# A change to a kernel

A Trainium2 kernel in Tile for eight cores. Each change is traced through the code before it is run; then its result is given, and at the end why.

## The inputs

From the reference program:

~~~python
D_MODEL = 1024
BATCH = 1
SEQ = 256
DEPTH = 2
D_MIX = D_MODEL
MLSTM_HEADS = 4
MLSTM_DQK = D_MODEL // 8
MLSTM_DV = D_MODEL // 8
MLSTM_WIDTH = MLSTM_HEADS * MLSTM_DV
CONV_WIDTH = D_MIX - MLSTM_WIDTH
CONV_K = 3
CHUNK = 64
N_GROUPS = 4
EXPERTS_PER_GROUP = 4
TOP_K = 2
D_EXPERT = D_MODEL // 2
ALPHA = (2 * DEPTH) ** 0.25
BETA = (8 * DEPTH) ** -0.25
LN_EPS = 1e-5
IN_SIZES = (MLSTM_HEADS * MLSTM_DQK, MLSTM_HEADS * MLSTM_DQK, MLSTM_WIDTH, MLSTM_WIDTH,
            MLSTM_HEADS, MLSTM_HEADS, CONV_WIDTH, CONV_WIDTH, CONV_WIDTH)
D_IN = sum(IN_SIZES)
kernel_name = 'hybrid_mlstm_shortconv_hiermoe_deepnorm_adaln'
_drawn_inputs = setup_float32
def setup_float32(seed: int = 0) -> dict:
    key = jax.random.key(0)
    ks = jax.random.split(key, 24)
    nrm = jax.random.normal
    H = MLSTM_HEADS
    G, E, F = N_GROUPS, EXPERTS_PER_GROUP, D_EXPERT
    x = nrm(ks[0], (BATCH, SEQ, D_MODEL), jnp.float32)
    c = nrm(ks[1], (BATCH, D_MODEL), jnp.float32)
    w_ada = nrm(ks[2], (DEPTH, D_MODEL, 6 * D_MODEL)) * (0.2 * D_MODEL ** -0.5)
    b_ada = 0.02 * nrm(ks[3], (DEPTH, 6 * D_MODEL))
    w_in = nrm(ks[4], (DEPTH, D_MODEL, D_IN)) * D_MODEL ** -0.5
    b_i = 0.1 * nrm(ks[5], (DEPTH, H))
    b_f = jnp.linspace(3.0, 6.0, H)[None, :] + 0.1 * nrm(ks[6], (DEPTH, H))
    b_gates = jnp.concatenate([b_i, b_f], axis=-1)
    mh_norm_w = 1.0 + 0.02 * nrm(ks[7], (DEPTH, MLSTM_WIDTH))
    w_conv = nrm(ks[8], (DEPTH, CONV_K, CONV_WIDTH)) * CONV_K ** -0.5
    w_out = nrm(ks[9], (DEPTH, D_MIX, D_MODEL)) * (BETA * D_MIX ** -0.5)
    ln1_g = 1.0 + 0.02 * nrm(ks[10], (DEPTH, D_MODEL))
    ln1_b = 0.02 * nrm(ks[11], (DEPTH, D_MODEL))
    w_grp = nrm(ks[12], (DEPTH, D_MODEL, G)) * D_MODEL ** -0.5
    b_grp = 0.01 * nrm(ks[13], (DEPTH, G))
    w_router = nrm(ks[14], (DEPTH, D_MODEL, G * E)) * D_MODEL ** -0.5
    b_router = 0.01 * nrm(ks[15], (DEPTH, G * E))
    w_gate = nrm(ks[16], (DEPTH, G, E, D_MODEL, F)) * D_MODEL ** -0.5
    w_up = nrm(ks[17], (DEPTH, G, E, D_MODEL, F)) * D_MODEL ** -0.5
    w_down = nrm(ks[18], (DEPTH, G, E, F, D_MODEL)) * (BETA * F ** -0.5)
    ln2_g = 1.0 + 0.02 * nrm(ks[19], (DEPTH, D_MODEL))
    ln2_b = 0.02 * nrm(ks[20], (DEPTH, D_MODEL))
    return {'x': x, 'c': c, 'w_ada': w_ada, 'b_ada': b_ada, 'w_in': w_in, 'b_gates': b_gates,
            'mh_norm_w': mh_norm_w, 'w_conv': w_conv, 'w_out': w_out, 'ln1_g': ln1_g,
            'ln1_b': ln1_b, 'w_grp': w_grp, 'b_grp': b_grp, 'w_router': w_router,
            'b_router': b_router, 'w_gate': w_gate, 'w_up': w_up, 'w_down': w_down,
            'ln2_g': ln2_g, 'ln2_b': ln2_b}
def setup_float32(seed=0):
    import zlib
    import numpy as np
    out = dict(_drawn_inputs(seed))
    spreads = {}
    factors = {'mh_norm_w': 8.0, 'b_grp': 23.018, 'b_router': 20.486}
    for name, (base, spread) in spreads.items():
        noise = np.random.default_rng([zlib.crc32(name.encode()), seed]).standard_normal(out[name].shape)
        drawn = base * np.exp(spread * noise) if base else spread * noise
        out[name] = jnp.asarray(drawn.astype(out[name].dtype))
    for name, factor in factors.items():
        out[name] = (out[name] * factor).astype(out[name].dtype)
    return out
def setup_inputs():
    return {k: jnp.asarray(v).astype(jnp.bfloat16) for k, v in setup_float32(0).items()}
~~~

## The kernel

This version passes the check below. Parts that the changes do not touch are left out, as marked.

~~~python
import contextlib
import numpy as np
import ml_dtypes
import concourse.bass as bass
import concourse.tile as tile
from concourse import mybir
BF = mybir.dt.bfloat16
F32 = mybir.dt.float32
H16 = mybir.dt.float16
I32 = mybir.dt.int32
ACT = mybir.ActivationFunctionType
OP = mybir.AluOpType
AX = mybir.AxisListType
GROUPS = [list(range(8))]
ALL8 = ("core_a", "core_b", "hbm")
ALPHA = 4.0 ** 0.25
EPS = 1e-5
CAP = 64
NEG = -1e30
def input_shard_spec():
    return {
        "c": (None, ALL8),
        "w_ada": (None, ALL8, None),
        "w_out": (None, ALL8, None),
        "w_gate": (None, ("core_a", "core_b"), "hbm", None, None),
        "w_up": (None, ("core_a", "core_b"), "hbm", None, None),
        "w_down": (None, ("core_a", "core_b"), "hbm", None, None),
    }
def _consts():
# ... lines 30 to 33 left out
    iota = np.tile(np.arange(CAP, dtype=np.float32)[None], (128, 1))
# ... lines 35 to 49 left out
def kernel(tc, ins, outs):
    nc = tc.nc
    class InOrder:
        def __init__(self, eng):
            self.eng = eng
        def __getattr__(self, name):
            f = getattr(self.eng, name)
            def call(*a, **k):
                r = f(*a, **k)
                return tc.keep_in_program_order(r) if hasattr(r, "ins") else r
            return call
    V, S, T, Y = (InOrder(e) for e in (nc.vector, nc.scalar, nc.tensor, nc.sync))
    P = nc.gpsimd
# ... lines 63 to 71 left out
    sb = es.enter_context(tc.sbuf_pool(name="sb", bufs=1))
    wp = es.enter_context(tc.sbuf_pool(name="wp", bufs=1))
    pp = es.enter_context(tc.psum_pool(name="pp", bufs=1))
    def bank(i, dt=F32):
        return pp.tile([128, 512 if dt == F32 else 1024], dt, name=f"bank{i}", tag=f"bank{i}")
    def after(a, b):
        tc.add_manual_dep(a.ins, b.ins.name, mybir.DependencyInfo(mybir.DependencyClass.NoSync, mybir.DependencyReason.DATA), reason="order")
    W = [dict() for _ in range(2)]
    inflight = []
    def wdma(out, in_, depth=6):
        d = Y.dma_start(out=out, in_=in_)
        if len(inflight) >= depth:
            tc.add_manual_dep(d.ins, inflight[-depth].ins.name, mybir.DependencyInfo(mybir.DependencyClass.Sync, mybir.DependencyReason.DATA), reason="few in flight")
        inflight.append(d)
    c_sb = sb.tile([128, 1], BF, name="c_sb")
    Y.dma_start(out=c_sb[:], in_=ins["c"][0, :].rearrange("(p o) -> p o", o=1))
    cb = sb.tile([128, 704], BF, name="cb")
    cf = sb.tile([128, 448], F32, name="cf")
# ... lines 90 to 92 left out
    lnc = sb.tile([64, 128], BF, name="lnc")
    x_sb = sb.tile([128, 2, 1024], BF, name="x_sb", tag="xo")
    def load_bada(l, q):
        W[l]["bada"] = wp.tile([48, 128], BF, name=f"bada{l}")
        q.dma_start(out=W[l]["bada"][:], in_=ins["b_ada"][l].rearrange("(b p) -> b p", p=128))
    def load_ada(l, part):
        d = W[l]
        if part == 0:
            d["adaA"] = wp.tile([128, 2048], BF, name=f"adaA{l}")
            n = 2 if l == 0 else 4
            w = 2048 // n
            for i in range(n):
                wdma(d["adaA"][:, w * i : w * i + w], ins["w_ada"][l, :, w * i : w * i + w])
        else:
            d["adaB"] = wp.tile([128, 4096], BF, name=f"adaB{l}", tag="adaB")
            n = 4 if l == 0 else 8
            w = 4096 // n
            for i in range(n):
                wdma(d["adaB"][:, w * i : w * i + w], ins["w_ada"][l, :, 2048 + w * i : 2048 + w * i + w])
    def ada(l, b):
        return W[l]["adaA"][:, 128 * b : 128 * b + 128] if b < 16 else W[l]["adaB"][:, 128 * (b - 16) : 128 * (b - 15)]
    def load_in(l):
        d = W[l]
        d["win"] = wp.tile([128, 8, 512], BF, name=f"win{l}", tag="win")
        src = ins["w_in"][l].rearrange("(k p) n -> p k n", p=128)
        offs = [hid * 128 + role * 2056 + 512 * j for j in range(3)] + [hid * 128 + role * 1544 + 1536]
        for j in (2, 1, 0, 3):
            for h in range(2):
                wdma(d["win"][:, 4 * h : 4 * h + 4, 128 * j : 128 * j + 128], src[:, 4 * h : 4 * h + 4, bass.ds(offs[j], 128)], 4)
            if l == 0 and j == 1:
                wdma(cf[:, 0:256], cf_d[:, 0:256])
            if l == 0 and j == 0:
                wdma(cb[:, 128:704], cb_d[:, 128:704])
    def load_gates(l, q):
        d = W[l]
        d["wg8"] = wp.tile([128, 8, 8], BF, name=f"wg8{l}")
        src = ins["w_in"][l].rearrange("(k p) n -> p k n", p=128)
        q.dma_start(out=d["wg8"][:], in_=src[:, :, 2048:2056])
        d["bg"] = wp.tile([1, 8], BF, name=f"bg{l}")
        q.dma_start(out=d["bg"][:], in_=ins["b_gates"][l : l + 1, :])
    def load_small(l, q):
        d = W[l]
        d["wnb"] = wp.tile([128, 1], BF, name=f"wnb{l}")
        q.dma_start(out=d["wnb"][:], in_=ins["mh_norm_w"][l, bass.ds(hid * 128, 128)].rearrange("(p o) -> p o", o=1))
        d["wcb"] = wp.tile([128, 3], BF, name=f"wcb{l}")
        with nc.allow_non_contiguous_dma("tiny"):
            q.dma_start(out=d["wcb"][:], in_=ins["w_conv"][l, :, bass.ds(hid * 128, 128)].rearrange("t p -> p t"))
    def load_router(l, q):
        d = W[l]
        d["wr"] = wp.tile([128, 8, 20], BF, name=f"wr{l}")
        q.dma_start(out=d["wr"][:, :, 0:4], in_=ins["w_grp"][l].rearrange("(k p) n -> p k n", p=128))
        q.dma_start(out=d["wr"][:, :, 4:20], in_=ins["w_router"][l].rearrange("(k p) n -> p k n", p=128))
        d["brb"] = wp.tile([1, 20], BF, name=f"brb{l}")
        q.dma_start(out=d["brb"][:, 0:4], in_=ins["b_grp"][l : l + 1, :])
        q.dma_start(out=d["brb"][:, 4:20], in_=ins["b_router"][l : l + 1, :])
    def load_out(l):
        d = W[l]
        d["wout"] = wp.tile([128, 1024], BF, name=f"wout{l}")
        for h in range(2):
            wdma(d["wout"][:, 512 * h : 512 * h + 512], ins["w_out"][l, :, 512 * h : 512 * h + 512])
    def load_moe(l, part):
        d = W[l]
        if part == 0:
            d["wgu"] = wp.tile([128, 2, 2, 8, 512], BF, name=f"wgu{l}")
            for e in range(2):
                for i, n in enumerate(("w_gate", "w_up")):
                    src = ins[n][l, 0, e].rearrange("(k p) f -> p k f", p=128)
                    for k in range(8):
                        wdma(d["wgu"][:, e, i, k, :], src[:, k, :])
        else:
            d["wd"] = wp.tile([128, 2, 4, 1024], BF, name=f"wd{l}", tag="wd")
            for h in range(2):
                for e in range(2):
                    src = ins["w_down"][l, 0, e].rearrange("(t p) d -> p t d", p=128)
                    for t in range(4):
                        wdma(d["wd"][:, e, t, 512 * h : 512 * h + 512], src[:, t, 512 * h : 512 * h + 512])
    Y.dma_start(out=cb[:, 0:128], in_=cb_d[:, 0:128])
    load_ada(0, 0)
    load_bada(0, Y)
    for j in range(2):
        wdma(x_sb[:, j, :], ins["x"][0, 128 * j : 128 * j + 128, :])
    S.preload_act_table_set("natural_log_exp_and_others")
    load_gates(0, Y)
    load_in(0)
    load_small(0, Y)
    load_ada(0, 1)
    selx = sb.tile([128, 2, 32], BF, name="selx")
    Y.dma_start(out=selx[:].rearrange("p j m -> p (j m)"), in_=sx_d[bass.ds(pid * 128, 128), :])
    for n, k in enumerate(("ln1_g", "ln1_b", "ln2_g", "ln2_b")):
        Y.dma_start(out=lnc[16 * n : 16 * n + 16, :], in_=ins[k][:, :].rearrange("l (k f) -> (l k) f", k=8))
    wdma(cf[:, 256:448], cf_d[:, 256:448])
    load_out(0)
    load_router(0, Y)
    load_bada(1, Y)
    load_gates(1, Y)
    load_small(1, Y)
    load_moe(0, 0)
    wd0_at = len(inflight)
    load_ada(1, 0)
    load_moe(0, 1)
    load_in(1)
    load_ada(1, 1)
    load_out(1)
    load_router(1, Y)
    load_moe(1, 0)
    load_moe(1, 1)
    eps_t = sb.tile([128, 1], F32, name="eps_t")
    V.memset(eps_t[:], EPS)
    ones_f = sb.tile([128, 128], F32, name="ones_f")
    V.memset(ones_f[:], 1.0)
    oneb = sb.tile([1, 128], BF, name="oneb")
    V.memset(oneb[:], 1.0)
    junk = sb.tile([128, 512], BF, name="junk")
    V.memset(junk[:], 0.0)
    jk = sb.tile([1, 1], F32, name="jk")
    zero = sb.tile([128, 256], F32, name="zero")
    P.memset(zero[:], 0.0)
    nones_f = sb.tile([128, 32], F32, name="nones_f")
    V.memset(nones_f[:], -1.0)
    def warm(n):
        pw_ = bank(7)
        for _ in range(n):
            T.matmul(pw_[:], lhsT=junk[:, 0:128], rhs=junk[:], start=True, stop=True)
    cnd = sb.tile([128, 3], F32, name="cnd")
    V.tensor_scalar(cnd[:, 0:1], c_sb[:], -80.0, None, op0=OP.max)
    S.activation(cnd[:, 1:2], cnd[:, 0:1], ACT.Exp, scale=-1.0)
    V.tensor_scalar(cnd[:, 1:2], cnd[:, 1:2], 1.0, None, op0=OP.add)
    V.reciprocal(cnd[:, 2:3], cnd[:, 1:2])
    cond = sb.tile([128, 1], BF, name="cond")
    V.tensor_mul(cond[:], c_sb[:], cnd[:, 2:3])
    idh = sb.tile([128, 128], H16, name="idh")
    V.tensor_copy(idh[:], idb)
    modT = [sb.tile([128, 48], F32, name=f"modT{l}") for l in range(2)]
    bT = [sb.tile([128, 48], F32, name=f"bT{l}") for l in range(2)]
    def mod_bias(l):
        pb = bank(5, BF)
        T.transpose(pb[:, 0:48], W[l]["bada"][:], idb[0:48, 0:48])
        V.tensor_copy(bT[l][:], pb[:, 0:48])
    def mod_mm(l, lo, hi, bk, part=None, copy=None):
        n = hi - lo
        pm = bank(bk)
        for b in range(lo, hi):
            T.matmul(pm[:, b - lo : b - lo + 1], lhsT=ada(l, b), rhs=cond[:], start=True, stop=True)
        if part is None:
            part = sb.tile([128, n], F32, name=f"mp{l}_{lo}")
        if copy is None:
            V.tensor_copy(part[:], pm[:, 0:n])
        return part if copy is None else pm
    def mod_ex(l, lo, hi, part):
        n = hi - lo
        allp = sb.tile([128, 8, n], F32, name=f"ma{l}_{lo}")
        with tc.collective(replica_groups=GROUPS, shared_outs=[allp[:]], sems=1) as cc:
            inc = cc.remote_dma_broadcast_einops(allp[:], part[:], remote_sem=cc.sems[0], repeat="R p f -> S p R f")
            cc.wait_inc(cc.sems[0], inc, acquire=[allp[:]])
        return allp
    def mod_sum(l, lo, hi, allp):
        V.tensor_reduce(modT[l][:, lo:hi], allp[:].rearrange("p r f -> p f r"), axis=AX.X, op=OP.add)
        V.tensor_add(modT[l][:, lo:hi], modT[l][:, lo:hi], bT[l][:, lo:hi])
    def mt(l, ty):
        return modT[l][:, 8 * ty : 8 * ty + 8]
    rowc = [sb.tile([128, 10, 8], H16, name=f"rowc{l}") for l in range(2)]
    rows = [{}, {}]
    def emit_rows(l, n, bk):
        pr = bank(bk)
        rows[l][n] = sb.tile([128, 2, 256], F32, name=f"rows{l}_{n}", tag=f"rows_{n}")
        for a in range(2):
            for h in range(2):
                for q in range(4):
                    T.matmul(pr[32 * q : 32 * q + 32, 256 * a + 128 * h : 256 * a + 128 * h + 128],
                             lhsT=rowc[l][:, 2 * n + a, 2 * q + h : 2 * q + h + 1].to_broadcast([128, 32]), rhs=idh[:],
                             start=True, stop=True, tile_position=(0, 32 * q))
        S.copy(rows[l][n][:].rearrange("p a f -> p (a f)"), pr[:])
    def row(l, i):
        return rows[l][i // 2][:, i % 2, :]
    warm(2)
    part = mod_mm(0, 0, 16, 6)
# ... lines 269 to 271 left out
    uT0 = sb.tile([128, 8, 256], H16, name="uT0", tag="uT")
# ... lines 273 to 281 left out
    sc1p = sb.tile([128, 8], F32, name="sc1p")
# ... lines 283 to 289 left out
    gl = sb.tile([128, 2, 8], F32, name="gl0")
# ... lines 291 to 296 left out
    x4 = sb.tile([128, 256], F32, name="x4_0")
    lnT = sb.tile([128, 4, 2, 8], F32, name="lnT")
    part0 = sb.tile([128, 32], F32, name="mp0")
    def setup():
        pxs = bank(5)
        for q in range(4):
            for j in range(2):
                T.matmul(pxs[32 * q : 32 * q + 32, 0:256], lhsT=selx[:, j, :], rhs=x_sb[:, j, 256 * q : 256 * q + 256],
                         start=j == 0, stop=j == 1, tile_position=(0, 32 * q))
        S.copy(x4[:], pxs[:, 0:256])
        pl = bank(6, BF)
        T.transpose(pl[:, 0:64], lnc[:], idb[0:64, 0:64])
        V.tensor_copy(lnT[:].rearrange("p n l k -> p (n l k)"), pl[:, 0:64])
        for m in range(2):
            V.tensor_copy(rowc[m][:, 3:5, :], lnT[:, 0:2, m, :])
            V.tensor_copy(rowc[m][:, 6:8, :], lnT[:, 2:4, m, :])
    def cols_mod(l):
        rc = rowc[l]
        Gc = sb.tile([128, 2, 8], F32, name=f"Gc{l}")
        V.scalar_tensor_tensor(Gc[:, 0, :], mt(l, 4), 1.0, lnT[:, 0, l, :], op0=OP.add, op1=OP.mult)
        V.scalar_tensor_tensor(Gc[:, 1, :], mt(l, 4), 1.0, lnT[:, 1, l, :], op0=OP.add, op1=OP.mult)
        V.tensor_add(Gc[:, 1, :], Gc[:, 1, :], mt(l, 3))
        V.tensor_scalar(rc[:, 0, :], mt(l, 2), 1.0, None, op0=OP.add)
        V.tensor_copy(rc[:, 1:3, :], Gc[:])
        V.tensor_scalar(rc[:, 5, :], mt(l, 5), 1.0, None, op0=OP.add)
        return Gc
    def fold(Gc, Bh, w, bias, n, nm, bk):
        wg = sb.tile([128, 8, n], F32, name=f"wf{nm}", tag=f"wf{nm}")
        nG = sb.tile([128, 8], H16, name=f"nG{nm}", tag=f"nG{nm}")
        V.tensor_scalar(nG[:], Gc, -1.0, None, op0=OP.mult)
        V.tensor_mul(wg[:], w[:], Gc.unsqueeze(2).to_broadcast([128, 8, n]))
        pr = bank(bk)
        for k in range(8):
            T.matmul(pr[0:32, 0:n], lhsT=nG[:, k : k + 1].to_broadcast([128, 32]), rhs=w[:, k, :], start=k == 0, stop=k == 7)
        for k in range(8):
            T.matmul(pr[0:32, 32 : 32 + n], lhsT=Bh[:, k : k + 1].to_broadcast([128, 32]), rhs=w[:, k, :], start=k == 0, stop=False)
        T.matmul(pr[0:32, 32 : 32 + n], lhsT=oneb[:, 0:32], rhs=bias[:], start=False, stop=True)
        rb = sb.tile([32, 2, n], F32, name=f"rb{nm}", tag=f"rb{nm}")
        V.tensor_copy(rb[:], pr[0:32, 0:64].rearrange("p (a n) -> p a n", a=2)[:, :, 0:n])
        return wg, rb
    def z_product(z, wg, n, st):
        pt = bank(1)
        uTr = sb.tile([128, 2, 128], F32, name="uTr", tag="uTr")
        for h in range(2):
            T.transpose(pt[:, 128 * h : 128 * h + 128], z[:, 128 * h : 128 * h + 128], idf)
        S.copy(uTr[:].rearrange("p h m -> p (h m)"), pt[:, 0:256])
        ms = stats(st)
        pl = bank(2)
        for h in range(2):
            for q in range(4):
                T.matmul(pl[0:32, 0:n], lhsT=uTr[:, h, 32 * q : 32 * q + 32], rhs=wg[:, 2 * q + h, :], start=h == 0 and q == 0, stop=h == 1 and q == 3)
        return pl, ms
    def finish_product(pl, ms, rb, n, o):
        lt = sb.tile([32, n], F32, name="lt", tag="lt")
        V.scalar_tensor_tensor(lt[:], rb[:, 0, :], ms[0:32, 0:1], pl[0:32, 0:n], op0=OP.mult, op1=OP.add)
        V.scalar_tensor_tensor(o, lt[:], ms[0:32, 3:4], rb[:, 1, :], op0=OP.mult, op1=OP.add)
    def token_mix(l, uT, gl, mid, mid_late):
        d = W[l]
        win = d["win"]
        mixT = sb.tile([128, 256], H16, name=f"mixT{l}")
        wcv = sb.tile([128, 3], F32, name=f"wcv{l}")
        wn = sb.tile([128, 1], F32, name=f"wn{l}")
        va = sb.tile([128, 2, 129], H16, name="va", tag="va")
        z = sb.tile([128, 258], F32, name="zc", tag="zc")
        P.memset(va[:, :, 128:129], 1.0)
        P.memset(z[:, 0:2], 0.0)
        def projT(ps, piece):
            for k in range(8):
                rhs, ov = uT(k)
                T.matmul(ov(ps), lhsT=win[:, k, 128 * piece : 128 * piece + 128], rhs=rhs, start=k == 0, stop=k == 7)
        with tc.If(pid < 4) as cmp:
            pkq, pkq2, pov, pov2, pa, pc = bank(1), bank(0), bank(2), bank(5), bank(3), bank(4)
            gs = sb.tile([128, 2, 2], F32, name="gs", tag="gs")
            gw = sb.tile([128, 2, 2], F32, name="gw", tag="gw")
            gc = sb.tile([128, 2], F32, name="gc", tag="gc")
            M = sb.tile([128, 256], F32, name="Mx", tag="Mx")
            D = sb.tile([128, 384], F32, name="Dm", tag="Dm")
            vT = sb.tile([128, 256], H16, name="vT", tag="vT")
            kq = sb.tile([128, 512], H16, name="kq", tag="kq")
            def gates_a():
                V.tensor_copy(gs[:], gl[:].rearrange("p j (t h) -> p t j h", t=2)[:, :, :, bass.ds(hid, 1)].rearrange("p t j o -> p t (j o)"))
                fp = gs[:, 1, :]
                V.scalar_tensor_tensor(gw[:, 0, :], fp, -1.0, fp, op0=OP.mult, op1=OP.max)
                S.activation(gw[:, 0, :], gw[:, 0, :], ACT.Exp, scale=-1.0)
                S.activation(gw[:, 0, :], gw[:, 0, :], ACT.Ln, bias=1.0)
                V.scalar_tensor_tensor(gw[:, 1, :], fp, 0.0, gw[:, 0, :], op0=OP.min, op1=OP.subtract)
            def gates_b():
                T.matmul(pc[:, 0:2], lhsT=incl, rhs=gw[:, 1, :], start=True, stop=False)
                T.matmul(pc[:, 1:2], lhsT=ones_f[:], rhs=gw[:, 1, 0:1], start=False, stop=True)
                V.tensor_sub(gc[:], gs[:, 0, :], pc[:, 0:2])
            def gates_c():
                for j in range(2):
                    T.matmul(pa[:, 128 * j : 128 * j + 128], lhsT=gc[:, j : j + 1].to_broadcast([128, 128]), rhs=idf, start=True, stop=True)
                V.tensor_tensor_scan(M[:], pa[:, 0:256], zero[:], 0.0, op0=OP.max, op1=OP.max)
                V.scalar_tensor_tensor(D[:, 0:256], M[:], -1.0, neg2, op0=OP.mult, op1=OP.add)
                V.scalar_tensor_tensor(D[:, 256:384], M[:, 128:256], -1.0, negm, op0=OP.mult, op1=OP.add)
            def gates_d():
                S.activation(D[:, 0:256], D[:, 0:256], ACT.Exp, bias=gc[:, 0:1])
                S.activation(D[:, 256:384], D[:, 256:384], ACT.Exp, bias=gc[:, 1:2])
            def v_copy():
                S.copy(vT[:], pov[:, 0:256])
            def k_copy():
                S.copy(kq[:, 0:256], pkq[:, 0:256])
            def q_copy():
                S.activation(kq[:, 256:512], pkq2[:, 0:256], ACT.Copy, scale=128.0 ** -0.5)
            gates_a()
            if l == 0:
                projT(pov[:, 0:256], 2)
                v_copy()
                gates_b()
                projT(pkq[:, 0:256], 1)
                k_copy()
                gates_c()
                projT(pkq2[:, 0:256], 0)
                q_copy()
                gates_d()
            else:
                gates_b()
                projT(pkq[:, 0:256], 1)
                k_copy()
                gates_c()
                projT(pkq2[:, 0:256], 0)
                q_copy()
                gates_d()
                projT(pov[:, 0:256], 2)
                V.tensor_copy(vT[:], pov[:, 0:256])
            pS = bank(3)
            T.matmul(pS[:, 0:256], lhsT=kq[:, 0:128], rhs=kq[:, 256:512], start=True, stop=True)
            T.matmul(pS[:, 256:384], lhsT=kq[:, 128:256], rhs=kq[:, 384:512], start=True, stop=True)
            pvt = bank(6, H16)
            for j in range(2):
                T.transpose(pvt[:, 128 * j : 128 * j + 128], vT[:, 128 * j : 128 * j + 128], idh[:])
            en = sb.tile([128, 2], F32, name="en", tag="en")
            mc = sb.tile([128, 2], F32, name="mc", tag="mc")
            dg = sb.tile([128, 128], F32, name="dg", tag="dg")
# ... lines 432 to 434 left out
            Pm = sb.tile([128, 384], H16, name="Pm", tag="Pm")
            V.tensor_mul(Pm[:], pS[:, 0:384], D[:])
            projT(pov2[:, 0:256], 3)
            sg = sb.tile([128, 256], F32, name="sg", tag="sg")
            V.tensor_scalar(sg[:], pov2[:, 0:256], -80.0, None, op0=OP.max)
            V.tensor_sub(mc[:], mc[:], pc[:, 0:2])
            V.tensor_scalar(mc[:], mc[:], 40.0, None, op0=OP.min)
            S.activation(sg[:], sg[:], ACT.Exp, scale=-1.0)
            S.activation(en[:], mc[:], ACT.Exp, scale=2.0)
            S.activation(sg[:], sg[:], ACT.Ln, bias=1.0)
            pn = bank(1)
            nv = pn[:, 0:258].rearrange("p (j v) -> p j v", j=2)
            T.matmul(nv[:, 0, :], lhsT=Pm[:, 0:128], rhs=va[:, 0, :], start=True, stop=True)
            T.matmul(nv[:, 1, :], lhsT=Pm[:, 128:256], rhs=va[:, 0, :], start=True, stop=False)
            T.matmul(nv[:, 1, :], lhsT=Pm[:, 256:384], rhs=va[:, 1, :], start=False, stop=True)
            mid()
            warm(2)
            dm = sb.tile([128, 2], F32, name="dm", tag="dm")
            V.tensor_copy(wn[:], d["wnb"][:])
            st = sb.tile([128, 2, 6], F32, name="hst", tag="hst")
            mv = sb.tile([128, 2, 2], F32, name="hmv", tag="hmv")
            rs = sb.tile([128, 2], F32, name="hrs", tag="hrs")
            hn = sb.tile([128, 2, 128], H16, name="hn", tag="hn")
# ... lines 458 to 461 left out
            for j in range(2):
                V.tensor_scalar(dm[:, j : j + 1], nv[:, j, 128:129], nv[:, j, 128:129], en[:, j : j + 1], op0=OP.mult, op1=OP.max)
            V.scalar_tensor_tensor(rs[:].unsqueeze(2), dm[:].unsqueeze(2), EPS, mv[:, :, 1:2], op0=OP.mult, op1=OP.add)
            S.activation(rs[:], rs[:], ACT.Ln)
            S.activation(rs[:], rs[:], ACT.Exp, scale=-0.5)
            S.activation(sg[:], sg[:], ACT.Exp, scale=-1.0)
            mid_late()
            ph = bank(6, H16)
            for j in range(2):
# ... lines 471 to 473 left out
        with cmp.Else():
            p0, p1, p2 = bank(0), bank(1), bank(2)
            projT(p2[:, 0:256], 2)
            projT(p1[:, 0:256], 1)
            projT(p0[:, 0:256], 0)
            mid()
            warm(4)
            mid_late()
            chs = sb.tile([128, 256], F32, name="chs", tag="Dm")
            t = sb.tile([128, 256], F32, name="tc", tag="sg")
            S.copy(chs[:], p2[:, 0:256])
            V.tensor_copy(wcv[:], d["wcb"][:])
            V.tensor_mul(z[:, 2:258], p1[:, 0:256], chs[:])
            V.tensor_scalar(t[:], z[:, 0:256], wcv[:, 0:1], None, op0=OP.mult)
            V.scalar_tensor_tensor(t[:], z[:, 1:257], wcv[:, 1:2], t[:], op0=OP.mult, op1=OP.add)
            V.scalar_tensor_tensor(t[:], z[:, 2:258], wcv[:, 2:3], t[:], op0=OP.mult, op1=OP.add)
            V.tensor_mul(mixT[:], p0[:, 0:256], t[:])
        return mixT
    def scatter_parts(parts, extra=None):
        rec = [sb.tile([128, 2, 512], H16, name=f"rec{h}", tag=f"rec{h}") for h in range(2)]
        outs_ = [rec[0][:], rec[1][:]] + ([extra[0][:]] if extra else [])
        with tc.collective(replica_groups=GROUPS, shared_outs=outs_, sems=len(outs_)) as cc:
            if extra:
                inc = cc.remote_dma_broadcast_einops(extra[0][:], extra[1][:], remote_sem=cc.sems[2], repeat="R p f -> S p R f")
                cc.wait_inc(cc.sems[2], inc, acquire=[outs_[2]])
            incs = []
            for h in range(2):
                incs.append(cc.remote_dma_broadcast_einops(rec[h][:].rearrange("p j f -> p (j f)"), parts[h][:].rearrange("p j f -> p (j f)"),
                                                           remote_sem=cc.sems[h], rearrange="R (S i) f -> S (R i) f"))
            for h in range(2):
                cc.wait_inc(cc.sems[h], incs[h], acquire=[outs_[h]])
        return rec
    def reduce_parts(rec):
        pz = bank(0)
        for q in range(4):
            for j in range(2):
                T.matmul(pz[32 * q : 32 * q + 32, 0:256], lhsT=sel[:, j, :], rhs=rec[q // 2][:, j, 256 * (q % 2) : 256 * (q % 2) + 256],
                         start=j == 0, stop=j == 1, tile_position=(0, 32 * q))
        return pz[:, 0:256]
    def out_proj(l, mixT):
        parts = []
        for h in range(2):
            part = sb.tile([128, 2, 512], H16, name=f"part{h}", tag=f"part{h}")
            for j in range(2):
                po = bank(1 + 2 * h + j)
                T.matmul(po[:], lhsT=mixT[:, 128 * j : 128 * j + 128], rhs=W[l]["wout"][:, 512 * h : 512 * h + 512], start=True, stop=True)
                if j == 0:
                    V.tensor_copy(part[:, j, :], po[:])
                else:
                    S.copy(part[:, j, :], po[:])
            parts.append(part)
        return parts
    def resid(pz, gate, xres):
        z = sb.tile([128, 256], F32, name="zln", tag="zln")
        st = sb.tile([128, 2], F32, name="lst", tag="lst")
        sq = sb.tile([128, 256], F32, name="sqln", tag="sqln")
        V.tensor_mul(z[:], pz, gate)
        V.scalar_tensor_tensor(z[:], xres[:], ALPHA, z[:], op0=OP.mult, op1=OP.add, accum_out=st[:, 0:1])
        S.activation(sq[:], z[:], ACT.Square, accum_out=st[:, 1:2])
        return z, st
    def stats(st):
        pm = bank(5)
        T.matmul(pm[:, 0:2], lhsT=avg, rhs=st[:], start=True, stop=True)
        ms = sb.tile([128, 4], F32, name="lms", tag="lms")
        V.tensor_copy(ms[:, 0:2], pm[:, 0:2])
        V.scalar_tensor_tensor(ms[:, 2:3], ms[:, 0:1], ms[:, 0:1], ms[:, 1:2], op0=OP.mult, op1=OP.subtract)
        S.activation(ms[:, 3:4], ms[:, 2:3], ACT.Ln, scale=-1.0, bias=eps_t[:, 0:1])
        S.activation(ms[:, 3:4], ms[:, 3:4], ACT.Exp, scale=-0.5)
        return ms
    def normed(z, ms, G, B, o):
        t = sb.tile([128, 256], F32, name="aff", tag="aff", bufs=2)
        V.scalar_tensor_tensor(t[:], z[:], ms[:, 0:1], G, op0=OP.subtract, op1=OP.mult)
        V.scalar_tensor_tensor(o, t[:], ms[:, 3:4], B, op0=OP.mult, op1=OP.add)
    def moe(l, pz, x4, wrg, rb):
        d = W[l]
        z, st = resid(pz, row(l, 0), x4)
        pl, ms = z_product(z, wrg, 20, st)
        warm(5)
        u2b = sb.tile([128, 256], H16, name="u2b", tag="u2b")
        r = sb.tile([32, 64], F32, name="rt", tag="rt")
        t1 = sb.tile([128, 256], F32, name="aff", tag="aff", bufs=2)
        V.scalar_tensor_tensor(t1[:], z[:], ms[:, 0:1], row(l, 1), op0=OP.subtract, op1=OP.mult)
        V.scalar_tensor_tensor(u2b[:], t1[:], ms[:, 3:4], row(l, 2), op0=OP.mult, op1=OP.add)
        finish_product(pl, ms, rb, 20, r[:, 0:20])
        V.tensor_reduce(r[:, 20:21], r[:, 0:4], axis=AX.X, op=OP.max, negate=True)
        pen = r[:, 24:28]
        V.tensor_scalar(pen, r[:, 0:4], r[:, 20:21], 0.0, op0=OP.add, op1=OP.is_lt)
        eg = sb.tile([32, 4], F32, name="eg", tag="eg")
        S.activation(eg[:], r[:, 0:4], ACT.Exp, bias=r[:, 20:21], accum_out=r[:, 21:22])
        elm = sb.tile([32, 16], F32, name="elm", tag="elm")
        V.scalar_tensor_tensor(elm[:].rearrange("p (g e) -> p g e", g=4), pen.unsqueeze(2).to_broadcast([32, 4, 4]), NEG,
                               r[:, 4:20].rearrange("p (g e) -> p g e", g=4), op0=OP.mult, op1=OP.add)
        v8 = sb.tile([32, 8], F32, name="v8", tag="v8")
        V.max(v8[:], elm[:])
        V.tensor_scalar(r[:, 22:23], v8[:, 0:1], -1.0, None, op0=OP.mult)
        V.reciprocal(r[:, 28:29], r[:, 21:22])
        ee = sb.tile([32, 16], F32, name="ee", tag="ee")
        e_act = S.activation(ee[:], elm[:], ACT.Exp, bias=r[:, 22:23])
        comb = sb.tile([32, 16], F32, name="comb", tag="comb")
        V.scalar_tensor_tensor(comb[:], elm[:], v8[:, 1:2], ee[:], op0=OP.is_ge, op1=OP.mult, accum_out=r[:, 23:24])
        V.reciprocal(r[:, 23:24], r[:, 23:24])
        c_last = V.tensor_scalar(comb[:], comb[:], r[:, 23:24], r[:, 28:29], op0=OP.mult, op1=OP.mult)
        if l == 0:
            tc.add_manual_dep(inflight[wd0_at].ins, c_last.ins.name, mybir.DependencyInfo(mybir.DependencyClass.Sync, mybir.DependencyReason.DATA), reason="exchange first")
        pre = S.preload_act_table_set("silu_and_others")
        after(pre, e_act)
        ua = sb.tile([128, 4, 2, 256], H16, name="ua", tag="ua")
        wt = sb.tile([128, 2, 2], F32, name="wt", tag="wt")
        with tc.collective(replica_groups=GROUPS, shared_outs=[ua[:], wt[:]], sems=2) as cc:
            i0 = cc.remote_dma_broadcast_einops(ua[:].rearrange("p q j f -> p (q j) f"), u2b[:], remote_sem=cc.sems[0],
                                                repeat="R (a i) f -> S (R i) a f", sizes={"i": 16})
            i1 = cc.remote_dma_broadcast_einops(wt[:], comb[:], remote_sem=cc.sems[1],
                                                rearrange="R (j i) (S e) -> S (R i) j e", sizes={"i": 16, "e": 2})
            cc.wait_inc(cc.sems[0], i0, acquire=[ua[:]])
            cc.wait_inc(cc.sems[1], i1, acquire=[wt[:]])
        for n in (2, 3):
            emit_rows(l, n, 5 + n % 2)
        warm(3)
        xm = sb.tile([128, 256], F32, name=f"xm{l}")
        wt4 = wt[:].rearrange("p j e -> p (j e)")
        mk = sb.tile([128, 4], BF, name="mk", tag="mk")
        V.tensor_scalar(mk[:], wt4, 0.0, None, op0=OP.is_gt)
        nm = sb.tile([128, 4], F32, name="nmk", tag="nmk")
        V.tensor_scalar(nm[:], wt4, 0.0, 1000.0, op0=OP.is_le, op1=OP.mult)
        pk = bank(3)
        T.matmul(pk[:, 0:4], lhsT=tri, rhs=mk[:], start=True, stop=False)
        T.matmul(pk[:, 2:4], lhsT=ones, rhs=mk[:, 0:2], start=False, stop=True)
        T.matmul(pk[:, 8:10], lhsT=ones, rhs=mk[:, 0:2], start=True, stop=False)
        T.matmul(pk[:, 8:10], lhsT=ones, rhs=mk[:, 2:4], start=False, stop=True)
        rk = sb.tile([128, 4], F32, name="rk", tag="rk")
        V.tensor_add(rk[:], pk[:, 0:4], nm[:])
        cnt = sb.tile([1, 1], I32, name="cnt", tag="cnt")
        parts = [sb.tile([128, 2, 512], H16, name=f"part{h}", tag=f"part{h}") for h in range(2)]
        def chunk():
            pm = sb.tile([128, 4, CAP], H16, name="pm", tag="pm")
            pw = sb.tile([128, 4, CAP], H16, name="pw", tag="pw")
            io = iota
            for j in range(2):
                V.tensor_tensor(pm[:, 2 * j : 2 * j + 2, :], io.unsqueeze(1).to_broadcast([128, 2, CAP]),
                                rk[:, 2 * j : 2 * j + 2].unsqueeze(2).to_broadcast([128, 2, CAP]), op=OP.is_equal)
            V.tensor_reduce(cnt[:], pk[0:1, 8:10], axis=AX.X, op=OP.max)
            pmv = pm[:].rearrange("p (j e) s -> p j (e s)", j=2)
            pwv = pw[:].rearrange("p (j e) s -> p j (e s)", j=2)
            xe = sb.tile([128, 8, 128], H16, name="xe", tag="xe")
            for b in range(4):
                px = bank([4, 5, 0, 2][b])
                for kk in range(2):
                    for j in range(2):
                        T.matmul(px[:, 128 * kk : 128 * kk + 128], lhsT=ua[:, b, j, 128 * kk : 128 * kk + 128], rhs=pmv[:, j, :],
                                 start=j == 0, stop=j == 1)
                [V.tensor_copy, S.copy][b % 2](xe[:, 2 * b : 2 * b + 2, :].rearrange("p k s -> p (k s)"), px[:, 0:256])
            V.tensor_mul(pw[:], pm[:], wt4.unsqueeze(2).to_broadcast([128, 4, CAP]))
            normed(z, ms, row(l, 3), row(l, 4), xm[:])
            he = []
            for e in range(2):
# ... lines 629 to 635 left out
                sl = sb.tile([128, 256], F32, name=f"sl{e}", tag=f"sl{e}")
                silu[0] = S.activation(sl[:], pgu[:, 0:256], ACT.Silu)
                after(silu[0], pre)
                h_ = sb.tile([128, 4, 64], H16, name=f"he{e}", tag=f"he{e}")
                V.tensor_mul(h_[:].rearrange("p t s -> p (t s)"), sl[:], pgu[:, 256:512])
                he.append(h_)
            pwT = sb.tile([128, 2, 128], H16, name="pwT", tag="pwT")
            pq = bank(3, H16)
            for j in range(2):
                T.transpose(pq[:, 128 * j : 128 * j + 128], pwv[:, j, :], idh[:])
            S.copy(pwT[:].rearrange("p j t -> p (j t)"), pq[:, 0:256])
            if l == 0:
                mod_bias(1)
                mine[0] = mod_mm(1, 0, 16, 2)
            ys = sb.tile([128, 4, 256], H16, name="ys", tag="ys")
            for c in range(4):
                py = bank([4, 5, 0, 2][c])
                for ft in range(4):
                    for e in range(2):
                        T.matmul(py[64 * e : 64 * e + 64, 0:256], lhsT=he[e][:, ft, :], rhs=d["wd"][:, e, ft, 256 * c : 256 * c + 256],
                                 start=ft == 0, stop=ft == 3, tile_position=(0, 64 * e))
                [V.tensor_copy, S.copy][c % 2](ys[:, c, :], py[:, 0:256])
            for c in range(4):
                pc = bank([1, 3, 4, 5][c])
                for j in range(2):
                    T.matmul(pc[:, 256 * j : 256 * j + 256], lhsT=pwT[:, j, :], rhs=ys[:, c, :], start=True, stop=True)
                [V.tensor_copy, S.copy][c % 2](parts[c // 2][:, :, 256 * (c % 2) : 256 * (c % 2) + 256], pc[:].rearrange("p (j f) -> p j f", j=2))
        def overflow():
            N = 256 - CAP
            HN = N // 2
            io = sb.tile([128, N], F32, name="io2", tag="io2")
            for a in range(N // CAP):
                V.tensor_scalar(io[:, CAP * a : CAP * a + CAP], iota, float(CAP * (a + 1)), None, op0=OP.add)
            pm = sb.tile([128, 4, N], H16, name="pm2", tag="pm2")
            pw = sb.tile([128, 4, N], H16, name="pw2", tag="pw2")
            for a in range(4):
                V.tensor_scalar(pm[:, a, :], io[:], rk[:, a : a + 1], None, op0=OP.is_equal)
                V.tensor_scalar(pw[:, a, :], io[:], rk[:, a : a + 1], wt4[:, a : a + 1], op0=OP.is_equal, op1=OP.mult)
            pmv = pm[:].rearrange("p (j e) s -> p j (e s)", j=2)
            xe = sb.tile([128, 8, 2 * N], H16, name="xe2", tag="xe2")
            for k in range(8):
                px = bank(4 + k % 2)
                for j in range(2):
                    T.matmul(px[:, 0 : 2 * N], lhsT=ua[:, k // 2, j, 128 * (k % 2) : 128 * (k % 2) + 128], rhs=pmv[:, j, :], start=j == 0, stop=j == 1)
                V.tensor_copy(xe[:, k, :], px[:, 0 : 2 * N])
            he = sb.tile([128, 2, 4, N], H16, name="he2", tag="he2")
            for e in range(2):
                for ft in range(4):
                    pgu = bank([6, 0][ft % 2])
                    for i in range(2):
                        for k in range(8):
                            T.matmul(pgu[:, N * i : N * i + N], lhsT=d["wgu"][:, e, i, k, 128 * ft : 128 * ft + 128],
                                     rhs=xe[:, k, N * e : N * e + N], start=k == 0, stop=k == 7)
                    sl = sb.tile([128, N], F32, name="sl2", tag="sl2")
                    S.activation(sl[:], pgu[:, 0:N], ACT.Silu)
                    V.tensor_mul(he[:, e, ft, :], sl[:], pgu[:, N : 2 * N])
            pwT = sb.tile([HN, 4, 256], H16, name="pwT2", tag="pwT2")
            ys = sb.tile([HN, 4, 1024], H16, name="ys2", tag="ys2")
            for e in range(2):
                for g in range(2):
                    pq = bank(3, H16)
                    for j in range(2):
                        T.transpose(pq[0:HN, 128 * j : 128 * j + 128], pw[:, 2 * j + e, HN * g : HN * g + HN], idh[:])
                    V.tensor_copy(pwT[:, 2 * e + g, :], pq[0:HN, 0:256])
                    for h in range(2):
                        py = bank(4 + h)
                        for ft in range(4):
                            T.matmul(py[0:HN, :], lhsT=he[:, e, ft, HN * g : HN * g + HN], rhs=d["wd"][:, e, ft, 512 * h : 512 * h + 512], start=ft == 0, stop=ft == 3)
                        V.tensor_copy(ys[:, 2 * e + g, 512 * h : 512 * h + 512], py[0:HN, :])
            for h in range(2):
                for j in range(2):
                    pc = bank(2 * h + j)
                    for a in range(4):
                        T.matmul(pc[:], lhsT=pwT[:, a, 128 * j : 128 * j + 128], rhs=ys[:, a, 512 * h : 512 * h + 512], start=a == 0, stop=a == 3)
                    V.tensor_add(parts[h][:, j, :], parts[h][:, j, :], pc[:])
        silu, mine = [None], [None]
        chunk()
        n = nc.values_load(cnt[0:1, 0:1], min_val=0, max_val=256, skip_runtime_bounds_check_because="a count of 256 tokens")
        with tc.If(n > CAP, preferred_fallthrough_block=False):
            overflow()
        return parts, xm, mine[0]
    def ln_table(t):
        S.copy(jk[:], t[0:1, 1, 0:1])
        S.preload_act_table_set("natural_log_exp_and_others")
    Gn = sb.tile([128, 2, 8], F32, name="Gn")
    def next_mod(alln):
        mod_sum(1, 0, 16, alln)
        rc = rowc[0]
        V.scalar_tensor_tensor(Gn[:, 0, :], mt(1, 1), 1.0, lnT[:, 2, 0, :], op0=OP.add, op1=OP.mult)
        V.scalar_tensor_tensor(Gn[:, 1, :], mt(1, 1), 1.0, lnT[:, 3, 0, :], op0=OP.add, op1=OP.mult)
        V.tensor_copy(rc[:, 8, :], Gn[:, 0, :])
        V.tensor_add(rc[:, 9, :], Gn[:, 1, :], mt(1, 0))
    for l in range(2):
        pmid = [None]
        def mid():
            pmid[0] = mod_mm(l, 16, 48, 4, part0, copy=lambda *a: None)
        def mid_late():
            S.copy(part0[:], pmid[0][:, 0:32])
        mixT = token_mix(l, uT, gl, mid, mid_late)
        parts = out_proj(l, mixT)
        allp = sb.tile([128, 8, 32], F32, name=f"mb{l}", tag="mb")
        rec = scatter_parts(parts, (allp, part0))
        if l == 0:
            setup()
        warm(3)
        mod_sum(l, 16, 48, allp)
        Gc = cols_mod(l)
        emit_rows(l, 0, 5)
        emit_rows(l, 1, 6)
        ln_table(parts[1])
        wrg, rb = fold(Gc[:, 0, :], rowc[l][:, 2, :], W[l]["wr"], W[l]["brb"], 20, "r", 1)
        pz = reduce_parts(rec)
        parts, xm, mine = moe(l, pz, x4, wrg, rb)
        if l:
            rec = scatter_parts(parts)
        else:
            alln = sb.tile([128, 8, 16], F32, name="ma1")
            rec = scatter_parts(parts, (alln, mine))
            next_mod(alln)
            emit_rows(0, 4, 6)
            wgg, gb = fold(Gn[:, 0, :], rowc[0][:, 9, :], W[1]["wg8"], W[1]["bg"], 8, "g", 1)
        ln_table(parts[1])
        pz = reduce_parts(rec)
        z, st = resid(pz, row(l, 5), xm)
        if l == 0:
            pg, ms = z_product(z, wgg, 8, st)
        else:
            ms = stats(st)
        if l == 0:
            u1 = sb.tile([128, 256], H16, name="u1")
            g32 = sb.tile([32, 8], F32, name="g32")
            t1 = sb.tile([128, 256], F32, name="aff", tag="aff", bufs=2)
            V.scalar_tensor_tensor(t1[:], z[:], ms[:, 0:1], row(0, 8), op0=OP.subtract, op1=OP.mult)
            V.scalar_tensor_tensor(u1[:], t1[:], ms[:, 3:4], row(0, 9), op0=OP.mult, op1=OP.add)
            finish_product(pg, ms, gb, 8, g32[:])
            pt = bank(1, H16)
            for h in range(2):
                T.transpose(pt[:, 128 * h : 128 * h + 128], u1[:, 128 * h : 128 * h + 128], idh[:])
            um = sb.tile([128, 8, 32], H16, name="um")
            V.tensor_copy(um[:].rearrange("p (q h) m -> p h q m", h=2), pt[:, 0:256].rearrange("p (h q m) -> p h q m", h=2, q=4))
            uT1 = sb.tile([128, 8, 8, 32], H16, name="uT1", tag="uT")
            gl = sb.tile([128, 2, 8], F32, name="gl1")
            uT = lambda k: (uT1[:, :, k, :].rearrange("p r (j i) -> p j r i", j=2), lambda o: o.rearrange("p (j r i) -> p j r i", j=2, r=8))
            with tc.collective(replica_groups=GROUPS, shared_outs=[uT1[:], gl[:]], sems=2) as cc:
                ing = cc.remote_dma_broadcast_einops(gl[:], g32[:], remote_sem=cc.sems[1], repeat="R (j i) f -> S (R i) j f", sizes={"i": 16})
                inc = cc.remote_dma_broadcast_einops(uT1[:].rearrange("p r k m -> p r (k m)"), um[:].rearrange("p k m -> p (k m)"),
                                                     remote_sem=cc.sems[0], repeat="R p f -> S p R f")
                cc.wait_inc(cc.sems[1], ing, acquire=[gl[:]])
                cc.wait_inc(cc.sems[0], inc, acquire=[uT1[:]])
            x4 = sb.tile([128, 256], F32, name="x4_1")
            normed(z, ms, row(0, 6), row(0, 7), x4[:])
            warm(5)
        else:
            ob = sb.tile([128, 256], BF, name="ob")
            normed(z, ms, row(1, 6), row(1, 7), ob[:])
            oa = sb.tile([128, 2, 2, 2, 256], BF, name="oa", tag="xo")
            with tc.collective(replica_groups=GROUPS, shared_outs=[oa[:, 0], oa[:, 1]], sems=2) as cc:
                incs = [cc.remote_dma_broadcast_einops(oa[:, h].rearrange("p q j f -> p (q j) f"), ob[64 * h : 64 * h + 64, :], remote_sem=cc.sems[h],
# ... lines 794 to 801 left out
~~~

## The check

Each version is built for the chip and then run in the instruction-level simulator with its race detector on. The run must end, and the outputs must be finite and agree with the reference within bounds. A version can fail by a data race, a semaphore race, a deadlock, NaN or inf, wrong values, a read of memory that it has not written, or a refusal by the build. The simulator fills memory that was never written with NaN and refuses most reads of bytes that still belong to an earlier tile. Tile gives a tile its slot at its first write; tiles of one tag take their slots in the order in which the code first writes them, while other ready work may be reordered; a deadlock over slots is found when the kernel is built.

## Change 1, to the kernel above

~~~diff
--- before.py
+++ after.py
@@ -183,17 +183,27 @@
     wdma(cf[:, 256:448], cf_d[:, 256:448])
     load_out(0)
     load_router(0, Y)
+    at = {}
+    def mark(nm, n=0):
+        at[nm] = len(inflight) + n
+    def hold(nm, i):
+        tc.add_manual_dep(inflight[at[nm]].ins, i.ins.name, mybir.DependencyInfo(mybir.DependencyClass.Sync, mybir.DependencyReason.DATA), reason="exchange first")
+    mark("mix0", 8)
+    mark("u0", 26)
+    load_moe(0, 0)
+    load_ada(1, 0)
     load_bada(1, Y)
     load_gates(1, Y)
+    load_moe(0, 1)
+    mark("y0", 6)
+    load_in(1)
+    mark("um", 5)
+    load_ada(1, 1)
     load_small(1, Y)
-    load_moe(0, 0)
-    wd0_at = len(inflight)
-    load_ada(1, 0)
-    load_moe(0, 1)
-    load_in(1)
-    load_ada(1, 1)
     load_out(1)
     load_router(1, Y)
+    mark("mix1", 15)
+    mark("u1", 27)
     load_moe(1, 0)
     load_moe(1, 1)
     eps_t = sb.tile([128, 1], F32, name="eps_t")
@@ -403,8 +413,8 @@
             if l == 0:
                 projT(pov[:, 0:256], 2)
                 v_copy()
+                projT(pkq[:, 0:256], 1)
                 gates_b()
-                projT(pkq[:, 0:256], 1)
                 k_copy()
                 gates_c()
                 projT(pkq2[:, 0:256], 0)
@@ -412,14 +422,14 @@
                 gates_d()
             else:
                 gates_b()
+                gates_c()
+                gates_d()
                 projT(pkq[:, 0:256], 1)
                 k_copy()
-                gates_c()
                 projT(pkq2[:, 0:256], 0)
                 q_copy()
-                gates_d()
                 projT(pov[:, 0:256], 2)
-                V.tensor_copy(vT[:], pov[:, 0:256])
+                v_copy()
             pS = bank(3)
             T.matmul(pS[:, 0:256], lhsT=kq[:, 0:128], rhs=kq[:, 256:512], start=True, stop=True)
             T.matmul(pS[:, 256:384], lhsT=kq[:, 128:256], rhs=kq[:, 384:512], start=True, stop=True)
@@ -477,11 +487,11 @@
             projT(p1[:, 0:256], 1)
             projT(p0[:, 0:256], 0)
             mid()
-            warm(4)
-            mid_late()
+            warm(8)
             chs = sb.tile([128, 256], F32, name="chs", tag="Dm")
             t = sb.tile([128, 256], F32, name="tc", tag="sg")
             S.copy(chs[:], p2[:, 0:256])
+            mid_late()
             V.tensor_copy(wcv[:], d["wcb"][:])
             V.tensor_mul(z[:, 2:258], p1[:, 0:256], chs[:])
             V.tensor_scalar(t[:], z[:, 0:256], wcv[:, 0:1], None, op0=OP.mult)
@@ -520,8 +530,9 @@
                 if j == 0:
                     V.tensor_copy(part[:, j, :], po[:])
                 else:
-                    S.copy(part[:, j, :], po[:])
+                    last = S.copy(part[:, j, :], po[:])
             parts.append(part)
+        hold(f"mix{l}", last)
         return parts
     def resid(pz, gate, xres):
         z = sb.tile([128, 256], F32, name="zln", tag="zln")
@@ -553,7 +564,7 @@
         r = sb.tile([32, 64], F32, name="rt", tag="rt")
         t1 = sb.tile([128, 256], F32, name="aff", tag="aff", bufs=2)
         V.scalar_tensor_tensor(t1[:], z[:], ms[:, 0:1], row(l, 1), op0=OP.subtract, op1=OP.mult)
-        V.scalar_tensor_tensor(u2b[:], t1[:], ms[:, 3:4], row(l, 2), op0=OP.mult, op1=OP.add)
+        P.scalar_tensor_tensor(u2b[:], t1[:], ms[:, 3:4], row(l, 2), op0=OP.mult, op1=OP.add)
         finish_product(pl, ms, rb, 20, r[:, 0:20])
         V.tensor_reduce(r[:, 20:21], r[:, 0:4], axis=AX.X, op=OP.max, negate=True)
         pen = r[:, 24:28]
@@ -564,8 +575,8 @@
         V.scalar_tensor_tensor(elm[:].rearrange("p (g e) -> p g e", g=4), pen.unsqueeze(2).to_broadcast([32, 4, 4]), NEG,
                                r[:, 4:20].rearrange("p (g e) -> p g e", g=4), op0=OP.mult, op1=OP.add)
         v8 = sb.tile([32, 8], F32, name="v8", tag="v8")
+        V.tensor_reduce(r[:, 22:23], elm[:], axis=AX.X, op=OP.max, negate=True)
         V.max(v8[:], elm[:])
-        V.tensor_scalar(r[:, 22:23], v8[:, 0:1], -1.0, None, op0=OP.mult)
         V.reciprocal(r[:, 28:29], r[:, 21:22])
         ee = sb.tile([32, 16], F32, name="ee", tag="ee")
         e_act = S.activation(ee[:], elm[:], ACT.Exp, bias=r[:, 22:23])
@@ -573,8 +584,7 @@
         V.scalar_tensor_tensor(comb[:], elm[:], v8[:, 1:2], ee[:], op0=OP.is_ge, op1=OP.mult, accum_out=r[:, 23:24])
         V.reciprocal(r[:, 23:24], r[:, 23:24])
         c_last = V.tensor_scalar(comb[:], comb[:], r[:, 23:24], r[:, 28:29], op0=OP.mult, op1=OP.mult)
-        if l == 0:
-            tc.add_manual_dep(inflight[wd0_at].ins, c_last.ins.name, mybir.DependencyInfo(mybir.DependencyClass.Sync, mybir.DependencyReason.DATA), reason="exchange first")
+        hold(f"u{l}", c_last)
         pre = S.preload_act_table_set("silu_and_others")
         after(pre, e_act)
         ua = sb.tile([128, 4, 2, 256], H16, name="ua", tag="ua")
@@ -588,7 +598,7 @@
             cc.wait_inc(cc.sems[1], i1, acquire=[wt[:]])
         for n in (2, 3):
             emit_rows(l, n, 5 + n % 2)
-        warm(3)
+        warm(8 - 4 * l)
         xm = sb.tile([128, 256], F32, name=f"xm{l}")
         wt4 = wt[:].rearrange("p j e -> p (j e)")
         mk = sb.tile([128, 4], BF, name="mk", tag="mk")
@@ -659,7 +669,9 @@
                 pc = bank([1, 3, 4, 5][c])
                 for j in range(2):
                     T.matmul(pc[:, 256 * j : 256 * j + 256], lhsT=pwT[:, j, :], rhs=ys[:, c, :], start=True, stop=True)
-                [V.tensor_copy, S.copy][c % 2](parts[c // 2][:, :, 256 * (c % 2) : 256 * (c % 2) + 256], pc[:].rearrange("p (j f) -> p j f", j=2))
+                last = [V.tensor_copy, S.copy][c % 2](parts[c // 2][:, :, 256 * (c % 2) : 256 * (c % 2) + 256], pc[:].rearrange("p (j f) -> p j f", j=2))
+            if l == 0:
+                hold("y0", last)
         def overflow():
             N = 256 - CAP
             HN = N // 2
@@ -737,15 +749,16 @@
         rec = scatter_parts(parts, (allp, part0))
         if l == 0:
             setup()
+        ln_table(parts[1])
         warm(3)
         mod_sum(l, 16, 48, allp)
         Gc = cols_mod(l)
         emit_rows(l, 0, 5)
         emit_rows(l, 1, 6)
-        ln_table(parts[1])
         wrg, rb = fold(Gc[:, 0, :], rowc[l][:, 2, :], W[l]["wr"], W[l]["brb"], 20, "r", 1)
         pz = reduce_parts(rec)
         parts, xm, mine = moe(l, pz, x4, wrg, rb)
+        ln_table(parts[1])
         if l:
             rec = scatter_parts(parts)
         else:
@@ -754,8 +767,8 @@
             next_mod(alln)
             emit_rows(0, 4, 6)
             wgg, gb = fold(Gn[:, 0, :], rowc[0][:, 9, :], W[1]["wg8"], W[1]["bg"], 8, "g", 1)
-        ln_table(parts[1])
         pz = reduce_parts(rec)
+        warm(2)
         z, st = resid(pz, row(l, 5), xm)
         if l == 0:
             pg, ms = z_product(z, wgg, 8, st)
@@ -768,11 +781,13 @@
             V.scalar_tensor_tensor(t1[:], z[:], ms[:, 0:1], row(0, 8), op0=OP.subtract, op1=OP.mult)
             V.scalar_tensor_tensor(u1[:], t1[:], ms[:, 3:4], row(0, 9), op0=OP.mult, op1=OP.add)
             finish_product(pg, ms, gb, 8, g32[:])
+            warm(1)
             pt = bank(1, H16)
             for h in range(2):
                 T.transpose(pt[:, 128 * h : 128 * h + 128], u1[:, 128 * h : 128 * h + 128], idh[:])
             um = sb.tile([128, 8, 32], H16, name="um")
-            V.tensor_copy(um[:].rearrange("p (q h) m -> p h q m", h=2), pt[:, 0:256].rearrange("p (h q m) -> p h q m", h=2, q=4))
+            um_i = V.tensor_copy(um[:].rearrange("p (q h) m -> p h q m", h=2), pt[:, 0:256].rearrange("p (h q m) -> p h q m", h=2, q=4))
+            hold("um", um_i)
             uT1 = sb.tile([128, 8, 8, 32], H16, name="uT1", tag="uT")
             gl = sb.tile([128, 2, 8], F32, name="gl1")
             uT = lambda k: (uT1[:, :, k, :].rearrange("p r (j i) -> p j r i", j=2), lambda o: o.rearrange("p (j r i) -> p j r i", j=2, r=8))
@@ -784,7 +799,7 @@
                 cc.wait_inc(cc.sems[0], inc, acquire=[uT1[:]])
             x4 = sb.tile([128, 256], F32, name="x4_1")
             normed(z, ms, row(0, 6), row(0, 7), x4[:])
-            warm(5)
+            warm(9)
         else:
             ob = sb.tile([128, 256], BF, name="ob")
             normed(z, ms, row(1, 6), row(1, 7), ob[:])
~~~

### Trace

1. The hunks, in order.
- Load block: new `at`, `mark`, `hold`; the layer-1 loads on `Y` are reordered; `wd0_at` goes away.
- Gates, l == 0: `projT(pkq,1)` moves before `gates_b` (banks 1 and 4). Gates, l == 1: `gates_c` and `gates_d` move before the projections; `vT` is copied by `v_copy` (ScalarE).
- Else branch: `warm(8)`; `mid_late()` moves after the `chs` copy (banks 7, 4, 2).
- `out_proj`: keeps `last` and calls `hold(f"mix{l}", last)`.
- `moe`: `u2b` moves to `P`; `r[:, 22:23]` comes from a negated reduce; `hold(f"u{l}", c_last)`; `warm(8 - 4 * l)`.
- `chunk`: `hold("y0", last)` for l == 0.
- Main loop: both `ln_table` calls move earlier; `warm(2)`, `warm(1)` and `warm(9)`; `hold("um", um_i)`.

2. Which DMA does each mark name? The `wdma` calls are counted from 0.
- adaA0 0-1, x 2-3, win0 with its cf and cb pieces 4-13, adaB0 14-17, cf tail 18, wout0 19-20. The length is then 21, so mix0 = 29 and u0 = 47.
- wgu0 takes 2·2·8 = 32: 21-52. adaA1 53-56. wd0 takes 16: 57-72. Length 73, so y0 = 79.
- win1 73-80. Length 81, so um = 86. adaB1 81-88. wout1 89-90. Length 91, so mix1 = 106 and u1 = 118.
- wgu1 91-122, wd1 123-138. All indices exist when `hold` runs, because every load is traced before the loop.

3. Direction of the edge. In `wdma` the first argument is the new `d` and the second an older DMA it waits for. `hold` passes the DMA first and `i` second, so the DMA waits for the compute instruction. `Y` is wrapped in `InOrder`, so everything behind a held DMA on `Y` waits too. Question: does any held-for instruction need a transfer at or behind its own held DMA?

4. mix0 (DMA 29 waits for the last `S.copy` of `out_proj(0)`). That copy needs mixT, wout0 (19-20), win0, `small` of layer 0, and `mid` with adaB0 (14-17). `load_small(0, Y)` is before `load_ada(0, 1)`. All precede 29. No cycle.

5. u0 (DMA 47 waits for `c_last` of layer 0). Its inputs are wr0 and brb0 from `load_router(0, Y)`, selx, lnc, the cf tail (18), bada0 and adaB0; all are queued before DMA 21. `setup` fills `rowc[1]` from `lnT` alone, so nothing of layer 1 is needed. Layer-0 experts 47-52 are needed only after `c_last`. This edge closes.

6. y0 (DMA 79 waits for the last copy of parts in `chunk`, l == 0). The chunk reads wgu0 (to 52), wd0 (57-72), and through `mod_bias(1)` and `mod_mm(1, 0, 16, 2)` reads bada1 and adaA1 (53-56). `load_bada(1, Y)` now stands after `load_ada(1, 0)` and before wd0, so ahead of 79. It lies behind u0, but `c_last` precedes `mod_bias(1)` and does not need it. DMAs 73-78 write win1 in win0's slot, whose last reader is `token_mix(0)`. Closed by the queue position 72 < 79.

7. um (DMA 86 waits for `um_i`). Its chain holds `fold(..., W[1]["wg8"], W[1]["bg"], ...)`, and `load_gates(1, Y)` sits before wd0. `next_mod` needs adaA1 and bT1. win1, adaB1 and small1 are first read in `token_mix(1)`, which follows the `uT1` exchange and hence `um`. adaB1 reuses adaB0's slot, released after `mid` of layer 0. No loop back to 86.

8. mix1 (106) and u1 (118). `out_proj(1)` needs win1 (80), adaB1 (88), small1 and wout1 (89-90). `c_last` of layer 1 adds wr1 from `load_router(1, Y)`, queued before 91. wgu1 and wd1 are read after `c_last`. wd1 (123 on) needs wd0's slot, free after layer 0's chunk and overflow, which are before `c_last` of layer 1. Both are acyclic.

9. Is a collective behind the holds on `Y`? The printed broadcasts name no queue. Their traced position is after wd1's load, which itself needs layer 0's `moe` finished; the earlier text would lock on itself if they sat in `Y`'s order. The new holds add no different relation.

10. Gates, l == 0. `gates_b` writes bank 4 and `projT` bank 1; only TensorE's order of independent writes changes. Each accumulation group stays in its own bank.

11. Gates, l == 1. `gates_c` has TensorE write `pa` (bank 3) after VectorE wrote `gc`; VectorE then writes M and D; ScalarE exponentiates D. `pkq`, `pkq2` and `pov` are banks 1, 0 and 2. `pS = bank(3)` still comes after the scan that reads `pa`. ScalarE's order is D, k, q, v; each waits for something earlier on TensorE or VectorE, and neither waits on a later ScalarE copy before producing it. `vT` is written whole before the `pvt` transposes. Lines 432 to 434 are left out, but D and M are complete earlier than before.

12. Else branch. `mid` writes bank 4, `chs` reads p2 in bank 2, then `mid_late` reads bank 4 into `part0`. `part0` is still written before `scatter_parts` sends it. Bank 7 has no reader in `warm`, and its operand `junk` was zeroed.

13. `P.scalar_tensor_tensor`. Could GpSimd touch PSUM here? `t1` is an sb tile, `ms` an sb tile of F32, `row(l, 2)` the `rows` sb tile, `u2b` an sb fp16 tile: no PSUM operand. The Trainium skill's GPSIMD page states that core k works its own 16 partitions, and that a Pool instruction that reads partitions a different core wrote in the preceding Pool instruction needs a semaphore wait; the broadcast that reads `u2b` is a tracked consumer, and Tile makes that wait. Whether this opcode is accepted on GpSimd the Trainium skill does not say; elementwise mult and add are its ordinary work. `aff` with two buffers frees `t1` after this read, with no waiter inside the chain.

14. `r[:, 22:23]`. Max with `negate=True` over the 16 columns equals -v8[:, 0]. The same form is used for column 20. `v8[:, 1:2]` is still written by `V.max` before `comb`. Column 22 is written before `e_act` reads it.

15. `ln_table`. The first call reads `parts[1]` of `out_proj`, written before it and before `moe` takes the tag again. The second reads `moe`'s `parts[1]` after the overflow `If`; ScalarE keeps program order, so Silu is past. Both share reads with the sends, which only read. Later Copy, Square, Ln and Exp run under the set named.

16. Extra warms. `warm(2)` after `reduce_parts` uses bank 7 while `pz` stays in bank 0 and stats goes to bank 5. `warm(1)` precedes `pt` in bank 1, whose older tile was read by the `uTr` copy. `warm(8 - 4 * l)` gives 8 and 4. Lines 629 to 635 are left out, so the bank of `pgu` is unseen; Tile orders tiles of one tag either way.

17. Weighing. No cycle, unwritten read or value change follows from the printed lines. The riskiest new access is the held `Y` queue, above all the load of layer 1's gates and bias behind u0; it closes on `load_bada(1, Y)` and `load_gates(1, Y)` standing before DMA 57, hence before 79 and 86. The remaining doubt is the GpSimd opcode. The forecast is a pass.

Verdict before the run: it passes the check (chance of passing: 85 in 100).

### Result

The version was refused by the build.

~~~text
ValueError: I-831: Engine Pool is invalid for TensorScalarPtr instruction. Must be DVE. A scalar_tensor_tensor runs only on the Vector engine (DVE), and the compiler refuses the program. Use nc.vector.scalar_tensor_tensor
~~~

## Trying a fix

The build says that engine Pool is invalid for a TensorScalarPtr instruction and that a scalar_tensor_tensor runs only on DVE. `P` is `nc.gpsimd`, and the change turned the `u2b` line of `moe` into `P.scalar_tensor_tensor(...)`. Its operands `t1`, `ms`, `row(l, 2)` and `u2b` all lie in SBUF, so placement is not the complaint: the opcode is. Step 13 left this acceptance open, and step 17 forecast a pass all the same. The refusal comes before any run. A repair that keeps this fused multiply and add has to issue it on VectorE, as the message advises. Splitting it into two Pool instructions would add an intermediate and another rounding choice, so only the engine is restored. Every other printed scalar_tensor_tensor uses `V`; the other printed `P` computations are memsets.

~~~diff
--- before.py
+++ after.py
@@ -565,5 +565,5 @@
         t1 = sb.tile([128, 256], F32, name="aff", tag="aff", bufs=2)
         V.scalar_tensor_tensor(t1[:], z[:], ms[:, 0:1], row(l, 1), op0=OP.subtract, op1=OP.mult)
-        P.scalar_tensor_tensor(u2b[:], t1[:], ms[:, 3:4], row(l, 2), op0=OP.mult, op1=OP.add)
+        V.scalar_tensor_tensor(u2b[:], t1[:], ms[:, 3:4], row(l, 2), op0=OP.mult, op1=OP.add)
         finish_product(pl, ms, rb, 20, r[:, 0:20])
         V.tensor_reduce(r[:, 20:21], r[:, 0:4], axis=AX.X, op=OP.max, negate=True)
~~~

`u2b` again comes from the instruction of the passing kernel, in VectorE's program order before `finish_product`, and no tile or bank is added. The refusal may have hidden a fault in the rest of the change. The held DMAs 29, 47, 79, 86, 106 and 118 each stand behind what their compute instruction needs, and the moved gate steps keep their banks apart. The left-out lines keep a small doubt; a pass is expected. Chance of passing: 88 in 100.

The patched version passed the check.

The run confirms that the refusal is gone and that the whole change with this one line restored passes the check; the patched version was not run on a chip. The patch cures the fault, because the refused instruction no longer exists. It gives up one part of the change, the move of `u2b` to GpSimd. The printed code shows no other place to mend. No run tested the other hunks one by one.

## Why change 1 failed

The rule that decides the case comes from the build's message: the engine has to run the very instruction that the call builds, and this fused one belongs to the Vector engine. Before the change the line was issued through `V`, which kept it legal. The operands play no part, since all are SBUF tiles.

On a chip. The build refuses this version, so no program exists and nothing reaches a chip.

The trace in hindsight. Step 13 reached the right instruction and let it go. It tested the operands for PSUM, raised the question of whether the opcode is accepted on GpSimd, and answered it with "elementwise mult and add are its ordinary work". That assumed that a fused form with a pointer scalar is accepted wherever a plain add is.

The printed code gave a warning: the printed uses of `P` in the passing kernel are `memset` calls, and its `scalar_tensor_tensor` calls go through `V`. The Trainium skill's GPSIMD page describes a plain `tensor_tensor` add on that engine, which is support for the arithmetic and not for the fused instruction. Step 17 named the doubt and still called the `Y` queue the riskiest access.

Step 13 also covered the wait for the reader of `u2b` and the slot of `t1`; whether the engine takes the instruction itself was the missing test. The counts in steps 2 to 8 hold on a recount of the printed `wdma` calls: marks 29, 47, 79, 86, 106 and 118, and 139 transfers in all. The patched version keeps these holds, and it passed.

To carry over. When a change moves an instruction to another engine, check that the engine runs that exact instruction, not merely its arithmetic on those memories; a `scalar_tensor_tensor` belongs on the Vector engine only.
